# A change to a kernel

A Trainium2 kernel in raw Bass. Each change is traced through the code before it is run; then its result is given, and at the end why.

## The inputs

From the reference program:

~~~python
D_MODEL = 1024
BATCH = 1
SEQ = 2048
DEPTH = 1
DEC_BATCH = 8
DEC_SEQ = 1
PAST_LEN = 4096
PAGE_SIZE = 128
GLA_HEADS = 4
GLA_DV = D_MODEL // 2 // GLA_HEADS
GLA_DK = GLA_DV // 2
GLA_WIDTH = GLA_HEADS * GLA_DV
GLA_KWIDTH = GLA_HEADS * GLA_DK
GLA_RANK = 16
GLA_TAU = 16.0
GLA_CHUNK = 64
SWA_HEADS = 8
SWA_HD = 64
SWA_KV_HEADS = 2
SWA_GROUP = SWA_HEADS // SWA_KV_HEADS
SWA_WIDTH = SWA_HEADS * SWA_HD
SWA_KVWIDTH = SWA_KV_HEADS * SWA_HD
WINDOW = 128
MIX_WIDTH = GLA_WIDTH + SWA_WIDTH
EPS = 1e-6
NEG_INF = -1e30
SPLITS = (GLA_KWIDTH, GLA_KWIDTH, GLA_WIDTH, GLA_WIDTH, GLA_RANK,
          SWA_WIDTH, SWA_KVWIDTH, SWA_KVWIDTH, SWA_WIDTH)
IN_WIDTH = sum(SPLITS)
SPLIT_POINTS = [int(o) for o in np.cumsum(SPLITS)[:-1]]
kernel_name = "hymba_gla_swa_sink_step"
_drawn_inputs = setup_inputs
def setup_inputs(seed: int = 0) -> dict:
    key = jax.random.key(seed)
    ks = jax.random.split(key, 16)
    w_buf = min(WINDOW, PAST_LEN)
    f32 = jnp.float32
    return {
        "x_prompt": jax.random.normal(ks[0], (BATCH, SEQ, D_MODEL), f32),
        "x_sample": jax.random.normal(ks[1], (DEC_BATCH, DEC_SEQ, D_MODEL), f32),
        "state_gla": 0.5 * jax.random.normal(ks[2], (DEPTH, DEC_BATCH, GLA_HEADS, GLA_DK, GLA_DV), f32),
        "cache_win_k": jax.random.normal(ks[3], (DEPTH, DEC_BATCH, w_buf, SWA_KV_HEADS, SWA_HD), f32),
        "cache_win_v": jax.random.normal(ks[4], (DEPTH, DEC_BATCH, w_buf, SWA_KV_HEADS, SWA_HD), f32),
        "norm_in": 1.0 + 0.01 * jax.random.normal(ks[5], (DEPTH, D_MODEL), f32),
        "w_in": jax.random.normal(ks[6], (DEPTH, D_MODEL, IN_WIDTH), f32) * D_MODEL ** -0.5,
        "w_gate_up": jax.random.normal(ks[7], (DEPTH, GLA_RANK, GLA_KWIDTH), f32) * GLA_RANK ** -0.5,
        "b_gate": 0.1 * jax.random.normal(ks[8], (DEPTH, GLA_KWIDTH), f32),
        "gla_norm": 1.0 + 0.01 * jax.random.normal(ks[9], (DEPTH, GLA_DV), f32),
        "attn_sinks": 0.5 * jax.random.normal(ks[10], (DEPTH, SWA_HEADS), f32),
        "w_out": jax.random.normal(ks[11], (DEPTH, MIX_WIDTH, D_MODEL), f32) * MIX_WIDTH ** -0.5,
        "norm_f": 1.0 + 0.01 * jax.random.normal(ks[12], (D_MODEL,), f32),
    }
def setup_inputs(seed=0):
    import zlib
    import numpy as np
    out = dict(_drawn_inputs(seed))
    spreads = {}
    factors = {'norm_in': 3.645, 'gla_norm': 40.334, 'attn_sinks': 64.0, 'norm_f': 33.31}
    for name, (base, spread) in spreads.items():
        noise = np.random.default_rng([zlib.crc32(name.encode()), seed]).standard_normal(out[name].shape)
        drawn = base * np.exp(spread * noise) if base else spread * noise
        out[name] = __import__('jax').numpy.asarray(drawn.astype(out[name].dtype))
    for name, factor in factors.items():
        out[name] = (out[name] * factor).astype(out[name].dtype)
    return out
~~~

## The kernel

This version passes the check below. Parts that the changes do not touch are left out, as marked.

~~~python
from contextlib import ExitStack
import concourse.bass as bass
from concourse import mybir
F32 = mybir.dt.float32
F16 = mybir.dt.float16
BF16 = mybir.dt.bfloat16
I32 = mybir.dt.int32
ALU = mybir.AluOpType
ACT = mybir.ActivationFunctionType
AX = mybir.AxisListType
P = 128
D = 1024
DT = D // P
# ... lines 14 to 18 left out
HG, DK, DV = 4, 64, 128
# ... lines 20 to 23 left out
GROUPS = [("gqk", 512), ("sq", 512), ("sklow", 272), ("gv", 512), ("gg", 512), ("sg", 512)]
# ... lines 25 to 75 left out
class Ring:
    def __init__(self, banks, full, freed, filled):
        self.banks, self.full, self.freed = banks, full, freed
        self.filled = [(name, n) for name, n, _ in filled]
        count = {who: 0 for who in freed}
# ... lines 81 to 85 left out
    def bank(self, name, t):
        return self.banks[self.place[name, t.n] % 2]
    def wait_full(self, eng, name, t):
        eng.wait_ge(self.full, self.place[name, t.n] + 1)
    def wait_freed(self, eng, name, t):
        who, rank = self.release[name, t.n]
        eng.wait_ge(self.freed[who], rank)
    def wait_free(self, eng, name, t):
        i = self.place[name, t.n]
        if i >= 2:
            before, n = self.filled[i - 2]
            self.wait_freed(eng, before, Tile(n))
def on_pe(n):
    return n in (0, NT - 1)
# ... lines 100 to 104 left out
def hymba_step_kernel(nc, xT_d, xq_d, xsT_d, xs_d, w_d, gin_d, gout_d, wgu_d, bg_d, sink_d, normf_d, normfT_d,
                      state_d, kcT_d, vc_d, sinks_s_d, ident_d, tri_d, lvl_d, leafscan_d, band_d, older_d, window_d,
                      y_d, ys_d, Sp_d, kp_d, vp_d, Ss_d, ksT_d, vs_d):
    with ExitStack() as ctx:
# ... lines 109 to 124 left out
        gv = sb("gla_v", [P, 2, HG * DV])
# ... lines 126 to 168 left out
        window = gv[:, 1, 0:P]
        z_squares = gv[0:RANK, 1, P:P + HG * DK]
# ... lines 171 to 195 left out
        amax = sb("row_max", [P, 4])
# ... lines 197 to 215 left out
        w_hi_done = sem("w_hi_done")
        w_lo_done = sem("w_lo_done")
        first_in = sem("first_in")
        ones_set = sem("ones_set")
        zeros_set = sem("zeros_set")
        init = sem("init_done")
        scored = sem("score_scale")
        reader = {"bc": "dve", "gqk": "act", "sq": "dve", "sklow": "dve", "gv": "act", "gg": "act", "sg": "act"}
        pj_filled = [(u, n, reader[u]) for u, n in (
            ("bc", 0), ("sklow", 0), ("bc", 1), ("gqk", 0), ("sq", 0), ("sklow", 1), ("gv", 0), ("gqk", 1), ("sq", 1),
            ("gv", 1), ("gg", 0), ("sg", 0), ("gg", 1), ("sg", 1), ("bc", 2), ("gqk", 2))]
        for n in range(1, NT - 1):
            pj_filled += [(u, n + ahead, reader[u]) for u, ahead in (
                ("bc", 2), ("sq", 1), ("sklow", 1), ("gv", 1), ("gg", 1), ("sg", 1), ("gqk", 2))]
        pj_filled += [(u, NT, who) for u, who in (
            ("kt", "act"), ("sklow", "act"), ("low", "act"), ("z", "dve"),
            ("gates", "act"), ("sq", "act"), ("kv0", "dve"), ("kv1", "dve"), ("sc", "act"),
            ("kv2", "dve"), ("pT", "dve"), ("kv3", "dve"), ("o", "dve"), ("pv", "dve"), ("ss", "dve"),
            ("y", "dve"), ("hs", "dve"))]
# ... lines 235 to 245 stand in the diff
            if on_pe(n):
                tr_filled += [("og0", n, "dve"), ("og1", n, "dve")]
        tr_filled += [("SU", NT - 1, "dve")]
        tr = Ring(banks[4:6], sem("turn_full"), {"act": sem("turn_freed_act"), "dve": sem("turn_freed_dve")}, tr_filled)
        low_turned = sem("first_low_turned")
        ident_half = sem("ident_half_made")
        cleared = sem("stacks_cleared")
        z_summed = sem("gate_weight_squares_summed")
        z_dve = sem("gate_scale_steps")
        z_split = sem("gate_weight_split")
# ... lines 256 to 259 left out
        dve_u = Events(sem("dve_norm"), ["ms", "n0", "n1", "rstd", "diag", "lo"])
# ... lines 261 to 278 left out
        dve_o = Events(sem("dve_out"), ["sg", "amw", "oms", "on0", "on1", "orstd", "gg", "am", "amc", "rsc", "rscs", "gsc0",
# ... lines 280 to 288 left out
        smp = {"act": Events(sem("sample_act"), ["az", "ez", "l1", "a", "es", "oln", "oexp", "hln", "hexp"]),
               "dve": Events(sem("sample_dve"), [
                   "ns", "mz", "la", "kT", "mx", "nm", "den", "rden", "pn", "sq", "n0", "n1", "rstd", "on", "gg", "am", "amc", "rsc", "rscs", "og", "hi", "lo",
# ... lines 292 to 317 left out
        s_x = wpart(DT * NS).rearrange("p (d b) -> p d b", d=DT)
        s_y = wpart(DT * NS).rearrange("p (d b) -> p d b", d=DT)
        s_h2 = wpart(DT * NS).rearrange("p (d b) -> p d b", d=DT)
        s_on = wpart(7 * NS * HG).rearrange("p (s c) -> p s c", s=7)
        s_am = wpart(6 * NS).rearrange("p (s b) -> p s b", s=6)
        s_hn = wpart(6 * NS).rearrange("p (s b) -> p s b", s=6)
        s_sink = sb("sample_sinks", [NS * 8, 2])
        s_knew = sb("sample_k_new", [P, NS])
        s_vnew_t = sb("sample_v_new", [NS, P])
        s_vnew = s_vnew_t[:, :]
# ... lines 328 to 333 stand in the diff
            return 16 * (2 * (t.n - 1) + u // 2 + 1)
        def s_state(b):
            return s_states_at[b // (NS // 2)][:, b % (NS // 2)]
        def head(u, i):
            return (u // 2 * 2 + i) * KVH + u % 2
        def w_slice(g, w_in, w_out):
            if g < len(GROUPS):
                return w_in[:, :, COL[GROUPS[g][0]]:COL[GROUPS[g][0]] + GROUPS[g][1]]
            c = (g - len(GROUPS)) * D // OUT_GROUPS
            return w_out[:, :, c:c + D // OUT_GROUPS]
# ... lines 344 to 366 left out
        def _(sp):
# ... lines 368 to 415 left out
            def turn_rows(t):
                at_ring.wait_full(sp, "y1", t + -1)
# ... lines 418 to 429 left out
            def body(t):
# ... lines 431 to 447 left out
                if t.n == NT - 2:
# ... lines 449 to 452 left out
                    pj.wait_full(sp, "sq", t + 2)
                    sp.dma_start(s_kT, kcT_d).then_inc(kT_in, 16)
                    sp.dma_start(s_v[0:P - 1], vc_d).then_inc(v_in, 16)
                    pj.wait_freed(sp, "sklow", t + 2)
# ... lines 457 to 485 left out
        def _(pe):
# ... lines 487 to 493 left out
            def bc(t):
                n = t.tokens
                pj.wait_free(pe, "bc", t)
                dve_u.wait(pe, "diag", t)
                nc.tensor.matmul(pj.bank("bc", t)[:, 0:n], ones[0:n, :].broadcast_to([n, P]), diag[0:n, 0:n],
                                 start=True, stop=True).then_inc(pj.full, 1)
# ... lines 500 to 513 left out
            def proj_rest(t, name, d0, d1=DT):
                mm = rows(t, pj.bank(name, t), 0, COL[name], 512, d0, d1)
                if d1 == DT:
                    mm.then_inc(pj.full, 1)
# ... lines 518 to 544 left out
            def proj(t, name, d1=DT, between={}):
                if t.static and t.off <= 1:
                    i = PREP.index([g for g, _ in GROUPS].index(name))
                    pe.wait_ge(w_lo_done, i + 1)
                pj.wait_free(pe, name, t)
                dve_u.wait(pe, "lo", t)
                bank = pj.bank(name, t)
                if name in ("gqk", "sq"):
                    for f in range(4):
                        mm = features(t, bank, f * P, COL[name] + f * P, 1)
                        for step, i in between.get(f, ()):
                            step(i)
                elif name == "sklow":
                    features(t, bank, 0, COL[name], 1)
                    mm = rows(t, bank, P, COL[name] + P, P + RANK)
                else:
                    mm = rows(t, bank, 0, COL[name], 512, 0, d1)
                if d1 == DT:
# ... lines 563 to 570 stand in the diff
                    if not (t.static and t.off == 0):
                        win_kept.wait(pe, "win", t + -1)
                for i in range(2):
# ... lines 574 to 586 stand in the diff
                act_w.wait(pe, f"p{u}", t)
                bank = tr.bank(name, t)
                for i in range(2):
                    tp = nc.tensor.transpose(bank[:, i * P:i * P + P], PR[:, u % 2, i, :], ident[:, :])
                tp.then_inc(tr.full, 1)
            def values(t, u):
                if u == 0:
                    if t.static and t.off == 0:
                        pe.wait_ge(z_taken, 1)
                    else:
                        dve_o.wait(pe, "sg", t + -1)
# ... lines 598 to 608 left out
            def turn_low(t):
                tr.wait_free(pe, "glT", t)
                pj.wait_freed(pe, "sklow", t + 1)
                nc.tensor.transpose(tr.bank("glT", t).bitcast(F16)[0:STACK, 0:P], glow16[:, 1 - t.p, :],
                                    ident16[:, :]).then_inc(tr.full, 1)
            def gate_up(t):
# ... lines 615 to 620 left out
                mm.then_inc(tr.full, 1)
            def first_turn_low():
                pj.wait_freed(pe, "sklow", Tile(0))
# ... lines 624 to 633 left out
            def leaf_scores(t):
                for h in range(2):
                    at_ring.wait_free(pe, f"leaf{h}", t)
                dve_g.wait(pe, "leaf", t)
                for f in range(FT):
                    for h in range(2):
                        r = h * DK
                        mm = nc.tensor.matmul(at_ring.bank(f"leaf{h}", t)[:, f * P:f * P + P],
                                              EX[r:r + DK, S_LEAFK, f, :], QL[r:r + DK, f, :], start=True, stop=True)
                        if f == FT - 1:
                            mm.then_inc(at_ring.full, 1)
            def level_scores(t, name, l0):
                at_ring.wait_free(pe, name, t)
                dve_g.wait(pe, "QF", t)
                bank = at_ring.bank(name, t)
# ... lines 649 to 653 left out
                mm.then_inc(at_ring.full, 1)
            def turn_keys(t):
# ... lines 656 to 659 left out
                tp.then_inc(tr.full, 1)
            def gla_out(t):
                if not (t.static and t.off == 0):
                    dve_o.wait(pe, "gg", t + -1)
                    tr.wait_freed(pe, "SU", t + -1)
                at_ring.wait_freed(pe, "L2", t)
                pj.wait_freed(pe, "gv", t)
# ... lines 667 to 672 left out
                for h in range(HG):
                    mm = nc.tensor.matmul(accG[:, h * DV:h * DV + DV], AT[:, h, :],
                                          gv[:, t.p, h * DV:h * DV + DV], start=False, stop=h == HG - 1,
                                          skip_group_check=True)
                mm.then_inc(pe_o.sem, 1)
            def state_update(t):
# ... lines 679 to 681 left out
                for h in range(HG):
                    r, f = DK * (h % 2), h // 2
                    mm = nc.tensor.matmul(bank[r:r + DK, f * DV:f * DV + DV], KST[:, h * DK:h * DK + DK],
                                          gv[:, t.p, h * DV:h * DV + DV], start=True, stop=True)
                mm.then_inc(tr.full, 1)
            def turn_out(t, g):
# ... lines 688 to 695 left out
                tp.then_inc(tr.full, 1)
            def out_proj(t, g, d0=0, d1=DT):
                n = t.tokens
                name = f"y{g}"
                if d0 == 0:
                    at_ring.wait_free(pe, name, t)
                if g == 0 and d0 == 0:
                    if on_pe(t.n):
# ... lines 704 to 709 left out
                mm = split_product(at_ring.bank(name, t)[0:n, :],
                                   [(ogT_hi[:, f, 0:n], ogT_lo[:, f, 0:n], wo_hi[:, f, c:c + 512], wo_lo[:, f, c:c + 512])
                                    for f in range(d0, d1)], start=d0 == 0, stop=d1 == DT)
                if d1 == DT:
                    mm.then_inc(at_ring.full, 1)
# ... lines 715 to 718 left out
            def s_turn_low():
                bank = s_begin("low")
                pj.wait_freed(pe, "sklow", S)
                nc.tensor.transpose(bank[0:RANK, 0:NS], glow[:, :], ident[0:NS, 0:NS]).then_inc(pj.full, 1)
            def s_gate_up():
# ... lines 724 to 728 left out
                mm.then_inc(pj.full, 1)
            def s_turn_keys():
                bank = s_begin("kt")
                pj.wait_freed(pe, "gqk", S)
                for f in range(FT):
                    tp = nc.tensor.transpose(bank[0:NS, f * P:f * P + P], gk[:, S.p, f, 0:NS], ident[:, :])
                tp.then_inc(pj.full, 1)
            def s_scores():
                bank = s_begin("sc")
                pj.wait_freed(pe, "sq", S)
# ... lines 739 to 742 left out
                mm.then_inc(pj.full, 1)
            def s_outer(r):
# ... lines 745 to 747 left out
                for b in range(2):
                    for h in range(HG):
                        c, o = (2 * b + h // 2) * DV, DK * (h % 2)
                        mm = nc.tensor.matmul(bank[o:o + DK, c:c + DV], s_km[r][:, b, h * DK:h * DK + DK],
                                              gv[0:NS, S.p, h * DV:h * DV + DV], start=True, stop=True)
                mm.then_inc(pj.full, 1)
            def s_turn_probs():
                bank = s_begin("pT")
                after(pe, "dve_pn")
                nc.tensor.transpose(bank[:, 0:NS * 8], s_p, ident[0:NS * 8, 0:NS * 8]).then_inc(pj.full, 1)
            def s_values():
# ... lines 759 to 763 left out
                mm.then_inc(pj.full, 1)
            def s_gates(f0, f1):
                bank = s_begin("gates") if f0 == 0 else pj.bank("gates", S)
                mm = features(S, bank, f0 * NS, COL["gg"] + f0 * P, f1 - f0, step=NS)
                if f1 == DT:
                    mm.then_inc(pj.full, 1)
            def s_gv(d0, d1):
                if d0 == 0:
                    dve_o.wait(pe, "gg", S + -2)
                mm = rows(S, accG, 0, COL["gv"], 512, d0, d1)
                if d1 == DT:
                    mm.then_inc(s_gv_full, 1)
            def s_gla_out(b0, b1):
# ... lines 777 to 786 left out
                if b1 == NS:
                    mm.then_inc(pj.full, 1)
            def s_sum(name, step, src):
                bank = s_begin(name)
                after(pe, step)
                nc.tensor.matmul(bank[:, 0:src.shape[1]], ones[:, :].broadcast_to([P, P]), src, start=True, stop=True
                                 ).then_inc(pj.full, 1)
            def s_out_proj():
# ... lines 795 to 801 left out
                mm.then_inc(pj.full, 1)
# ... lines 803 to 809 left out
            bc(Tile(0))
# ... lines 811 to 814 left out
            proj(Tile(0), "sklow")
            bc(Tile(1))
            gram(2)
            bound(2)
            proj(Tile(0), "gqk", between={1: [(gram, 3)]})
            bound(3)
            proj(Tile(0), "sq", between={0: [(gram, 4)], 2: [(bound, 4)]})
            proj(Tile(1), "sklow")
            gram(5)
            proj(Tile(0), "gv", 2)
            bound(5)
            proj_rest(Tile(0), "gv", 2)
            first_turn_low()
            gram(6)
            proj(Tile(1), "gqk", between={0: [(bound, 6)], 1: [(gram, 7)], 2: [(bound, 7)]})
            pe.wait_ge(init, 1)
            scores(Tile(0), 0)
            proj(Tile(1), "sq", between={0: [(first_gate_up, ())]})
            def body(t):
                nxt = t + 1
                early = t.static and t.off == 0
                if early:
                    turn_probs(t, 0)
                    turn_probs(t, 1)
                    scores(t, 1)
                    proj(nxt, "gv")
                    proj(t, "gg")
                    values(t, 0)
                    values(t, 1)
                    leaf_scores(t)
                    turn_probs(t, 2)
                    turn_probs(t, 3)
                    proj(t, "sg")
                    values(t, 2)
                    level_scores(t, "L1", 0)
                    values(t, 3)
                    level_scores(t, "L2", 2)
                    turn_keys(t)
# ... lines 853 to 860 stand in the diff
                    values(t, 0)
                    values(t, 1)
                    proj_rest(nxt, "gv", 4)
                    level_scores(t, "L1", 0)
                    level_scores(t, "L2", 2)
                    turn_keys(t)
                    turn_low(t)
                    values(t, 2)
                    values(t, 3)
                proj(nxt, "gg", 3)
                gate_up(t)
                gla_out(t)
                state_update(t)
                proj_rest(nxt, "gg", 3)
                if early:
                    proj(nxt, "sg", 5)
                    turn_out(t, 0)
                    turn_out(t, 1)
                    proj_rest(nxt, "sg", 5)
                    out_proj(t, 0, 0, 5)
                    bc(t + 2)
                    out_proj(t, 0, 5)
                    out_proj(t, 1)
                    proj(t + 2, "gqk")
                else:
                    proj(nxt, "sg")
                    proj(t + 2, "gqk")
# ... lines 888 to 891 left out
            scores(t, 0)
            s_turn_keys()
            proj(S, "sklow")
# ... lines 895 to 897 left out
            scores(t, 1)
# ... lines 899 to 914 left out
            level_scores(t, "L1", 0)
            level_scores(t, "L2", 2)
# ... lines 917 to 919 left out
            proj(S, "sq")
# ... lines 921 to 942 left out
        def _(act):
# ... lines 944 to 953 left out
            def split_u(t):
                n = t.tokens
                pj.wait_freed(act, "bc", t)
                if not (t.static and t.off < 2):
                    pj.wait_full(act, "sg", t + -2)
                nc.scalar.copy(u_hi[:, t.p, :, 0:n], xT[:, :, 0:n]).then_inc(act_u.sem, 1)
            def take_qk(t):
                n = t.tokens
                pj.wait_full(act, "gqk", t)
                bank = pj.bank("gqk", t)[:, :].rearrange("p (f c) -> p f c", f=4)
                nc.scalar.activation(gq[:, t.p, :, 0:n], bank[:, 0:2, 0:n], ACT.Identity, scale=invq[:, 0:1])
                nc.scalar.activation(gk[:, t.p, :, 0:n], bank[:, 2:4, 0:n], ACT.Identity,
                                     scale=inv[:, 0:1]).then_inc(pj.freed["act"], 1)
            def take_sq(t):
                n = t.tokens
                pj.wait_full(act, "sq", t)
                bank = pj.bank("sq", t)[:, :].rearrange("p (f c) -> p f c", f=4)
                if t.sample:
                    after(act, "pool_qsz")
                    for h in range(KVH):
                        r = h * HD
                        q = nc.scalar.activation(s_qs[r:r + HD].rearrange("p (b c) -> p b c", b=NS)[
                            :, :, GRP * h:GRP * h + GRP], bank[r:r + HD, :, 0:n].rearrange("p f b -> p b f"),
                            ACT.Identity, scale=invq[r:r + HD, 1:2])
                    q.then_inc(pj.freed["act"], 1)
                else:
                    nc.scalar.activation(q16[:, t.p, 0], bank, ACT.Identity, scale=V_UNIT).then_inc(act_q.sem, 1)
            def take_gate(t, g):
                n, name = t.tokens, ("gg", "sg")[g]
                pj.wait_full(act, name, t)
                if g == 0 and t.n > 0:
                    if on_pe(t.n - 1):
# ... lines 986 to 988 left out
                if g == 1 and t.n > 0 and not on_pe(t.n - 1):
                    dve_o.wait(act, "gsc1", t + -1)
                nc.scalar.activation(gates[0:n, g * 512:g * 512 + 512], pj.bank(name, t)[0:n, :], ACT.Silu,
                                     scale=inv[0:n, 4 + g:5 + g]).then_inc(pj.freed["act"], 1)
            def take_gv(t):
                pj.wait_full(act, "gv", t)
                nc.scalar.activation(gv[:, t.p, :], pj.bank("gv", t)[:, :], ACT.Identity, scale=inv[:, 3:4]
                                     ).then_inc(pj.freed["act"], 1)
            def take_low(t):
                tr.wait_full(act, "glT", t)
                nc.scalar.copy(glT16[:, :], tr.bank("glT", t).bitcast(F16)[0:STACK, 0:P]).then_inc(tr.freed["act"], 1)
# ... lines 1000 to 1011 left out
                nc.scalar.activation(EX[:, 1], EX[:, 1], ACT.Ln, bias=1.0).then_inc(act_g.sem, 1)
            def decays(t):
                dve_g.wait(act, "scan", t)
                nc.scalar.activation(EX[:, S_INTER], bsum[:, :, :], ACT.Exp, scale=1 / TAU)
                nc.scalar.activation(dec[:, :].unsqueeze(2), bsum[:, :, P - 1:P], ACT.Exp, scale=1 / TAU)
                pool_g.wait(act, "leaf", t)
                nc.scalar.activation(EX[:, S_LEAFK], EX[:, S_LEAFQ], ACT.Exp, scale=-1 / TAU)
                nc.scalar.activation(EX[:, S_LEAFQ], EX[:, S_LEAFQ], ACT.Exp, scale=1 / TAU).then_inc(act_g.sem, 1)
                pool_g.wait(act, "D", t)
# ... lines 1021 to 1027 stand in the diff
                                             bias=wst[:, 0, k:k + 1], accum_out=wst[:, 1, k:k + 1])
                e.then_inc(act_w.sem, 1)
            def probs_hi(t, u):
                tr.wait_full(act, f"pt{u}", t)
                if u >= 2:
                    pe_pv.wait(act, f"pv{u - 2}", t)
                elif not (t.static and t.off == 0):
                    pe_pv.wait(act, f"pv{u + 2}", t + -1)
                nc.scalar.activation(PT[:, u % 2, 0, 0], tr.bank(f"pt{u}", t)[:, 0:2 * P].rearrange(
                    "p (h c) -> p h c", h=2), ACT.Identity, scale=P_TOP).then_inc(act_p.sem, 1)
            def rows_hi(t, u):
                if prob_unit(t, u) > 2:
                    act.wait_ge(pr_turned[u % 2], turned_count(t, u) - 16)
                act_w.wait(act, f"p{u}", t)
                nc.scalar.activation(pr16[:, u % 2, 0], PR[:, u % 2], ACT.Identity, scale=P_TOP
                                     ).then_inc(act_p.sem, 1)
            def sink_term(t):
                dve_w.wait(act, "esi", t)
                nc.scalar.activation(wst[:, 2, :], wst[:, 2, :], ACT.Exp).then_inc(act_w.sem, 1)
            def take_kst(t):
                tr.wait_full(act, "KST", t)
                nc.scalar.copy(KST[:, :], tr.bank("KST", t)[:, 0:2 * P]).then_inc(tr.freed["act"], 1)
# ... lines 1050 to 1071 left out
            def final_square(t):
                n = t.tokens
                at_ring.wait_freed(act, "y1", t)
# ... lines 1075 to 1093 left out
            def s_take_gv():
                act.wait_ge(s_gv_full, 1)
                nc.scalar.activation(gv[0:NS, S.p, :], accG[0:NS, :], ACT.Identity, scale=inv[0:NS, 3:4]
                                     ).then_inc(s_gv_taken, 1)
            def s_take_kt():
                pj.wait_full(act, "kt", S)
                nc.scalar.copy(s_kt, pj.bank("kt", S)[0:NS, 0:HG * DK]).then_inc(pj.freed["act"], 1)
            def s_take_kv():
                pj.wait_full(act, "sklow", S)
                bank = pj.bank("sklow", S)
                nc.scalar.activation(glow[:, :], bank[0:NS, 2 * P:2 * P + RANK], ACT.Identity, scale=inv[0:NS, 2:3])
                nc.scalar.activation(s_knew[:, :], bank[:, 0:NS], ACT.Identity, scale=inv[:, 2:3])
                nc.scalar.activation(s_vnew, bank[0:NS, P:2 * P], ACT.Identity, scale=inv[0:NS, 2:3]
                                     ).then_inc(pj.freed["act"], 1)
            def s_low():
                pj.wait_full(act, "low", S)
                nc.scalar.copy(glT[:, :], pj.bank("low", S)[0:RANK, 0:NS]).then_inc(pj.freed["act"], 1)
            def s_take_gates():
# ... lines 1112 to 1114 left out
                nc.scalar.activation(s_gates[:, 4:8], bank[:, 4:8], ACT.Silu, scale=inv[:, 5:6]
                                     ).then_inc(pj.freed["act"], 1)
# ... lines 1117 to 1127 left out
            def s_probs():
                after(act, "dve_nm")
                s_step(s_st[:, 3:4], s_sink[:, 0:1], ACT.Exp, bias=s_st[:, 1:2])
                nc.scalar.activation(s_p, pj.bank("sc", S)[0:NS * 8, 0:P], ACT.Exp, bias=s_st[:, 1:2],
                                     accum_out=s_st[:, 4:5]).then_inc(pj.freed["act"], 1)
# ... lines 1133 to 1145 left out
            for i in range(NG):
# ... lines 1147 to 1153 left out
                if i == 3:
                    take_sq(Tile(0))
# ... lines 1156 to 1160 left out
            def body(t):
                nxt = t + 1
                early = t.static and t.off == 0
                if early:
                    probs(t, 0)
                    probs(t, 1)
                    log_gate(t)
                    take_sq(nxt)
                    act.wait_ge(w_lo_done, NG)
                    probs_hi(t, 0)
                    probs_hi(t, 1)
                    decays(t)
                    take_gv(nxt)
                    probs(t, 2)
                    probs(t, 3)
# ... lines 1176 to 1191 stand in the diff
                    nc.scalar.preload_act_table_set(LOG_EXP_SET)
                else:
                    take_gv(nxt)
                take_kst(t)
                take_low(t)
                if early:
                    square_rows(t + 2)
                head_norm(t)
                log_gate(nxt)
                if early:
# ... lines 1202 to 1207 left out
                take_gate(nxt, 0)
                take_gate(nxt, 1)
                nc.scalar.preload_act_table_set(LOG_EXP_SET)
                decays(nxt)
                if early:
# ... lines 1213 to 1226 left out
            probs(t, 0)
            probs(t, 1)
# ... lines 1229 to 1233 left out
            probs(t, 2)
            probs(t, 3)
            sink_term(t)
# ... lines 1237 to 1243 left out
            take_sq(S)
# ... lines 1245 to 1253 left out
        def _(dve):
            V = nc.vector
            def rsqrt_step(ev, names, a, y0, tmp, y, t, gain=1.0):
                V.tensor_tensor(tmp, y0, y0, ALU.mult).then_inc(ev.sem, 1)
# ... lines 1258 to 1261 left out
                V.scalar_tensor_tensor(out=y, in0=tmp, scalar=1.5 * gain, in1=y0, op0=ALU.add,
# ... lines 1263 to 1268 left out
            def norm_x(t):
# ... lines 1270 to 1272 left out
                if not (t.static and t.off == 0):
                    pj.wait_full(dve, "bc", t + -1)
                V.tensor_scalar(diag[0:n, 0:n], ident[0:n, 0:n], s[:, 5:6], None, ALU.mult).then_inc(dve_u.sem, 1)
            def scale_u(t):
                n = t.tokens
                dve.wait_ge(xT_in, (t.n + 1) * 16)
                pj.wait_full(dve, "bc", t)
                for d in range(DT):
                    u = V.scalar_tensor_tensor(out=xT[:, d, 0:n], in0=xT[:, d, 0:n], scalar=ugain[:, d:d + 1],
                                               in1=pj.bank("bc", t)[:, 0:n], op0=ALU.mult, op1=ALU.mult)
                u.then_inc(pj.freed["dve"], 1)
# ... lines 1284 to 1288 left out
            def take_kv(t):
                pj.wait_full(dve, "sklow", t)
                bank = pj.bank("sklow", t)
                k = k16[:, t.p]
                V.tensor_scalar(k[:, 0, P:2 * P], bank[:, 0:P], V_UNIT, None, ALU.mult).then_inc(dve_k.sem, 1)
                V.tensor_scalar(vf[:, t.p, :], bank[:, P:2 * P], V_UNIT, None, ALU.mult)
                if t.static and t.off == NT - 1:
                    V.tensor_scalar(k_last, bank[:, 0:P], inv[:, 2:3], None, ALU.mult)
                g = glow16[:, t.p]
                low = bank[:, 2 * P:2 * P + RANK]
                V.tensor_scalar(g[:, 0:RANK], low, V_UNIT, None, ALU.mult).then_inc(dve_k.sem, 1)
                V.tensor_scalar(g[:, 64:STACK], low, V_UNIT, None, ALU.mult)
                dve_k.wait(dve, "kh", t)
                V.scalar_tensor_tensor(out=k[:, 1, P:2 * P], in0=bank[:, 0:P], scalar=V_UNIT,
                                       in1=k[:, 0, P:2 * P], op0=ALU.mult, op1=ALU.subtract)
                dve_k.wait(dve, "gh", t)
                V.scalar_tensor_tensor(out=g[:, 32:32 + RANK], in0=low, scalar=V_UNIT, in1=g[:, 0:RANK],
                                       op0=ALU.mult, op1=ALU.subtract).then_inc(pj.freed["dve"], 1)
            def split_v(t):
                v = v16[:, t.p]
                pj.wait_freed(dve, "sklow", t)
# ... lines 1310 to 1316 left out
            def take_sq(t):
                act_q.wait(dve, "qh", t)
                V.scalar_tensor_tensor(out=q16[:, t.p, 1], in0=pj.bank("sq", t)[:, :].rearrange(
                    "p (f c) -> p f c", f=GRP), scalar=V_UNIT, in1=q16[:, t.p, 0], op0=ALU.mult, op1=ALU.subtract
                                       ).then_inc(pj.freed["dve"], 1)
            def take_z(t):
# ... lines 1323 to 1327 left out
                z.then_inc(tr.freed["dve"], 1)
# ... lines 1329 to 1368 left out
            def assemble_leaves(t):
                for h in range(2):
                    at_ring.wait_full(dve, f"leaf{h}", t)
                    V.tensor_tensor(heads_of(h), at_ring.bank(f"leaf{h}", t)[:, 0:FT * P].rearrange(
                        "p (f c) -> p f c", f=FT), bcast(leafmask[:, :], 1, FT), ALU.mult
                                    ).then_inc(at_ring.freed["dve"], 1)
            def assemble_levels(t):
                at_ring.wait_freed(dve, "leaf1", t)
                at_ring.wait_full(dve, "L1", t)
                lv = at_ring.bank("L1", t)[:, :].rearrange("p (l h c) -> p l h c", l=2, h=HG)
                V.tensor_copy(AT[0:64, :, 64:128], lv[0:64, 0])
                V.tensor_copy(AT[0:32, :, 32:64], lv[0:32, 1, :, 0:32])
                V.tensor_copy(AT[64:96, :, 96:128], lv[64:96, 1, :, 32:64]).then_inc(at_ring.freed["dve"], 1)
                at_ring.wait_freed(dve, "L1", t)
                at_ring.wait_full(dve, "L2", t)
# ... lines 1384 to 1389 left out
                masked_copy(t, 3).then_inc(at_ring.freed["dve"], 1)
            def heads_of(h):
                return AT.rearrange("p (f h) c -> p f h c", h=2)[:, :, h, :]
            def masked_copy(t, l):
                s = LEVELS[l]
                return V.copy_predicated(
                    AT.rearrange("p h (b c) -> p h b c", c=2 * s)[:, :, :, s:2 * s],
                    bcast(lvlmask[:, l, :].bitcast(I32).rearrange("p (b c) -> p b c", c=s), 1, HG),
                    at_ring.bank("L2", t)[:, (l - 2) * 256:(l - 1) * 256].rearrange(
                        "p (h b c) -> p h b c", h=HG, c=s))
            def update_state(t):
                tr.wait_full(dve, "SU", t)
                bank = tr.bank("SU", t)
                for h in range(HG):
                    r, f = DK * (h % 2), h // 2
                    s = S_bd[r:r + DK, f, h % 2, :]
                    up = V.scalar_tensor_tensor(out=s, in0=s, scalar=dec[r:r + DK, f:f + 1],
# ... lines 1407 to 1419 stand in the diff
                dve_w.wait(dve, f"m{u}", t)
                V.tensor_copy(wst[:, 3, u:u + 1], nsink[:, u:u + 1])
                for i in range(2):
# ... lines 1423 to 1429 stand in the diff
                    "p (h c) -> p h c", h=2), scalar=P_TOP, in1=PT[:, u % 2, 0, 0], op0=ALU.mult, op1=ALU.subtract
                                       ).then_inc(tr.freed["dve"], 1)
                tr.wait_freed(dve, f"pt{u}", t)
                V.tensor_tensor(PT[:, u % 2, 1].rearrange("p l h c -> p (l h) c"),
                                PT[:, u % 2, 0].rearrange("p l h c -> p (l h) c"), bcast(older16[:, :], 1, 4),
                                ALU.mult).then_inc(dve_p.sem, 1)
            def rows_lo(t, u):
                act_p.wait(dve, f"h{u}", t)
                V.scalar_tensor_tensor(out=pr16[:, u % 2, 1], in0=PR[:, u % 2], scalar=P_TOP, in1=pr16[:, u % 2, 0],
                                       op0=ALU.mult, op1=ALU.subtract).then_inc(pr_split, 1)
            def mask_older(t, u):
                dve.wait_ge(pr_turned[u % 2], turned_count(t, u))
                V.tensor_tensor(PT[:, u % 2, 1].rearrange("p l h c -> p (l h) c"),
# ... lines 1443 to 1449 stand in the diff
                V.tensor_tensor(wst[:, 4, :], wst[:, 1, :], wst[:, 2, :], ALU.add).then_inc(dve_w.sem, 1)
                dve_w.wait(dve, "den", t)
                V.reciprocal(wst[:, 5, :], wst[:, 4, :]).then_inc(dve_w.sem, 1)
            def gate_window(t):
                n = t.tokens
                pool_w.wait(dve, "gs", t)
                pe_pv.wait(dve, "pv3", t)
                V.scalar_tensor_tensor(out=gates[0:n, 512:1024], in0=accS[0:n, :], scalar=vsc[0:n, :],
                                       in1=gates[0:n, 512:1024], op0=ALU.mult, op1=ALU.mult).then_inc(dve_o.sem, 1)
                dve_o.wait(dve, "sg", t)
# ... lines 1460 to 1465 left out
            def gate_gla(t):
# ... lines 1467 to 1470 left out
                pj.wait_freed(dve, "gg", t)
                for h in range(HG):
                    g = gates[0:n, h * DV:h * DV + DV]
                    gg = V.scalar_tensor_tensor(out=g, in0=accG[0:n, h * DV:h * DV + DV], scalar=o[:, 5, h:h + 1],
                                                in1=g, op0=ALU.mult, op1=ALU.mult)
                gg.then_inc(dve_o.sem, 1)
            def scale_rows(t):
                n = t.tokens
                a = amax[0:n]
                dve_o.wait(dve, "gg", t)
# ... lines 1481 to 1489 left out
                for g in range(2):
                    c = slice(g * 512, g * 512 + 512)
                    if on_pe(t.n):
# ... lines 1493 to 1500 left out
            def take_out(t, g):
# ... lines 1502 to 1504 left out
                V.tensor_tensor(ogT_lo[:, 4 * g:4 * g + 4, 0:n], bank[:, :, 0:n], ogT_hi[:, 4 * g:4 * g + 4, 0:n],
                                ALU.subtract).then_inc(tr.freed["dve"], 1)
            def residual(t, groups=range(OUT_GROUPS)):
# ... lines 1508 to 1510 left out
                for g in groups:
                    at_ring.wait_full(dve, f"y{g}", t)
                    x = xres[0:n, g * 512:g * 512 + 512]
                    V.scalar_tensor_tensor(out=x, in0=at_ring.bank(f"y{g}", t)[0:n, :], scalar=isc[0:n, g:g + 1],
                                           in1=x, op0=ALU.mult, op1=ALU.add).then_inc(at_ring.freed["dve"], 1)
# ... lines 1516 to 1576 left out
            def s_freed(ins):
                ins.then_inc(pj.freed["dve"], 1)
# ... lines 1579 to 1589 left out
            def s_window():
                dve.wait_ge(kT_in, 16)
                pj.wait_freed(dve, "sklow", S)
# ... lines 1593 to 1696 left out
            scale_u(Tile(0))
# ... lines 1698 to 1707 left out
            take_kv(Tile(0))
# ... lines 1709 to 1711 left out
            scale_u(Tile(1))
# ... lines 1713 to 1718 left out
            for i in range(3, NG):
                if i == NG - 1:
                    dve.wait_ge(w_lo_done, i)
                    row_max(Tile(0), 0)
                    row_max(Tile(0), 1)
# ... lines 1724 to 1727 left out
                if i < NG - 1:
                    if i < NG - 2:
                        square_sum(i + 1)
                    if i == 4:
                        take_kv(Tile(1))
# ... lines 1733 to 1741 left out
                if i == 3:
                    take_sq(Tile(0))
# ... lines 1744 to 1753 left out
            def body(t):
                nxt = t + 1
                early = t.static and t.off == 0
                if early:
                    sums(t)
                    take_sq(nxt)
                    take_pt(t, 0)
                    take_pt(t, 1)
                    row_max(t, 2)
                    row_max(t, 3)
                    sink_steps(t)
                    dve.wait_ge(init, 2)
                    factors(t)
                    take_pt(t, 2)
                    take_pt(t, 3)
                    assemble_leaves(t)
                    denominators(t)
# ... lines 1771 to 1795 stand in the diff
                    mean_square(t + 2)
                gate_window(t)
                mean_heads(t)
                update_state(t)
                gate_gla(t)
                scale_rows(t)
                if early:
                    take_out(t, 0)
                    take_out(t, 1)
                    norm_x(t + 2)
                sums(nxt)
                if early:
                    scale_u(t + 2)
                    split_u(t + 2)
                    factors(nxt)
# ... lines 1811 to 1813 left out
                else:
                    split_v(nxt)
                    if t.n != NT - 2:
                        factors(nxt)
# ... lines 1818 to 1825 left out
            row_max(t, 0)
            row_max(t, 1)
# ... lines 1828 to 1831 left out
            row_max(t, 2)
            row_max(t, 3)
            sink_steps(t)
            s_take_z()
            assemble_leaves(t)
            denominators(t)
# ... lines 1838 to 1871 left out
        def _(pool):
# ... lines 1873 to 1882 left out
            def gates_over_sums(t):
                dve_w.wait(pool, "rden", t)
                pj.wait_freed(pool, "sg", t)
# ... lines 1886 to 1912 left out
            pj.wait_freed(pool, "gqk", S)
# ... lines 1914 to 1931 left out
            pj.wait_full(pool, "sq", S)
# ... lines 1933 to 1939 left out
def _columns():
    import numpy as np
    heads = np.concatenate([np.arange(HD) + HD * (GRP * kv + f) for f in range(GRP) for kv in range(KVH)])
    gq, gk, gv, gg, low, sq, sk, sv, sg = np.split(
        np.arange(IN_W), np.cumsum([256, 256, 512, 512, 16, 512, 128, 128]))
    return [np.concatenate([gq, gk]), sq[heads], np.concatenate([sk, sv, low]), gv, gg, sg[heads]], heads
def kernel(**inputs):
# ... lines 1947 to 1964 left out
    for i, s in enumerate(LEVELS):
        pair = np.arange(P // 2) // s
        lvl[:, i] = (tok[:, None] // (2 * s) == pair[None, :]) & (tok[:, None] % (2 * s) < s)
# ... lines 1968 to 2018 left out
~~~

## The check

Each version is built for the chip and then run in the instruction-level simulator with its race detector on. The run must end, and the outputs must be finite and agree with the reference within bounds. A version can fail by a data race, a semaphore race, a deadlock, NaN or inf, wrong values, a read of memory that it has not written, or a refusal by the build. The simulator fills memory that was never written with NaN and refuses most reads of bytes that still belong to an earlier tile. The race detector takes semaphore waits and drains, with what follows from them, as order. Queue order serves between TensorE's matmuls and transposes, except in the row-tile case below; on another engine it does not order a compute instruction's write after an earlier compute instruction's read, whatever the distance. It also counts as data races, when nothing orders them, two engines on one PSUM bank and 32-partition quadrant, reads included; two matmuls from different row tiles of one tiling mode into one bank and quadrant; and two Pool instructions in which different Q7 cores both read or both write the same 16 partitions, the cores being counted from each operand's start partition. A wait on an engine's compute instruction covers its earlier compute instructions. Most reads of SBUF or PSUM bytes last written under another tensor's name are refused, padding included.

## Change 1, to the kernel above

~~~diff
--- before.py
+++ after.py
@@ -235,11 +235,14 @@
         pj = Ring(banks[0:2], sem("proj_full"), {"act": sem("proj_freed_act"), "dve": sem("proj_freed_dve")}, pj_filled)
         at_ring = Ring(banks[2:4], sem("attn_full"), {"dve": sem("attn_freed_dve")},
                        [(u, n, "dve") for n in range(NT) for u in (
-                           "s0", "s1", "s2", "s3", "leaf0", "leaf1", "L1", "L2", "y0", "y1")])
+                           "s0", "s1", "s2", "s3", "leaf0", "leaf1", "L1", "L2", "y0", "y1")
+                        if on_pe(n) or u not in ("s2", "s3")])
         tr_filled = []
         for n in range(NT):
             if on_pe(n):
                 tr_filled += [(f"pt{u}", n, "dve") for u in range(4)]
+            else:
+                tr_filled += [("s2", n, "dve"), ("s3", n, "dve")]
             tr_filled += [("KST", n, "act")]
             if n < NT - 1:
                 tr_filled += [("glT", n, "act"), ("z", n, "dve"), ("SU", n, "dve")]
@@ -328,6 +331,8 @@
         def after(eng, step):
             who, name = step.split("_")
             smp[who].wait(eng, name, Tile(0))
+        def score_ring(t, u):
+            return at_ring if u < 2 or on_pe(t.n) else tr
         def prob_unit(t, u):
             return 4 * (t.n - 1) + u + 1
         def turned_count(t, u):
@@ -563,8 +568,9 @@
                     mm.then_inc(pj.full, 1)
             def scores(t, pair):
                 units = [f"s{2 * pair + h}" for h in range(KVH)]
+                ring = score_ring(t, 2 * pair)
                 for name in units:
-                    at_ring.wait_free(pe, name, t)
+                    ring.wait_free(pe, name, t)
                 if pair == 0:
                     pj.wait_freed(pe, "sq", t)
                     pj.wait_freed(pe, "sklow", t)
@@ -574,13 +580,14 @@
                     for step, (lq, lk) in enumerate(((0, 0), (0, 1), (1, 0))):
                         for h, name in enumerate(units):
                             r = h * HD
-                            mm = nc.tensor.matmul(at_ring.bank(name, t)[:, i * 2 * P:(i + 1) * 2 * P],
+                            mm = nc.tensor.matmul(ring.bank(name, t)[:, i * 2 * P:(i + 1) * 2 * P],
                                                   q16[r:r + HD, t.p, lq, 2 * pair + i, :], k16[r:r + HD, t.p, lk, :],
                                                   start=step == 0, stop=step == 2)
                             if i == 1 and step == 2:
-                                mm.then_inc(at_ring.full, 1)
-            def first_scores(t):
+                                mm.then_inc(ring.full, 1)
+            def both_scores(t):
                 scores(t, 0)
+                scores(t, 1)
             def turn_probs(t, u):
                 name = f"pt{u}"
                 tr.wait_free(pe, name, t)
@@ -853,8 +860,7 @@
                     turn_low(t)
                 else:
                     bc(t + 2)
-                    proj(nxt, "sq", between={0: [(first_scores, t)]})
-                    scores(t, 1)
+                    proj(nxt, "sq", between={0: [(both_scores, t)]})
                     proj(nxt, "sklow")
                     proj(nxt, "gv", 4)
                     leaf_scores(t)
@@ -1021,7 +1027,7 @@
                 dve_g.wait(act, "D", t)
                 nc.scalar.activation(EX[:, 0:5], EX[:, 0:5], ACT.Exp, scale=1 / TAU).then_inc(act_g.sem, 1)
             def probs(t, u):
-                at_ring.wait_freed(act, f"s{u}", t)
+                score_ring(t, u).wait_freed(act, f"s{u}", t)
                 for i in range(2):
                     k = head(u, i)
                     e = nc.scalar.activation(PR[:, u % 2, i, :], PR[:, u % 2, i, :], ACT.Exp, scale=-1.0,
@@ -1176,16 +1182,14 @@
                     probs_hi(t, 2)
                     probs_hi(t, 3)
                 else:
-                    for u in range(2):
+                    for u in range(4):
                         probs(t, u)
                         rows_hi(t, u)
+                    take_sq(nxt)
                     final_root(t + -1)
-                    take_sq(nxt)
+                sink_term(t)
+                if not early:
                     split_u(t + 2)
-                    for u in range(2, 4):
-                        probs(t, u)
-                        rows_hi(t, u)
-                sink_term(t)
                 if early:
                     take_gate(t, 0)
                     take_gate(t, 1)
@@ -1407,13 +1411,14 @@
                                                 in1=bank[r:r + DK, f * DV:f * DV + DV], op0=ALU.mult, op1=ALU.add)
                 up.then_inc(tr.freed["dve"], 1)
             def row_max(t, u):
-                at_ring.wait_full(dve, f"s{u}", t)
+                ring = score_ring(t, u)
+                ring.wait_full(dve, f"s{u}", t)
                 if u >= 2 and on_pe(t.n):
                     tr.wait_full(dve, f"pt{u - 2}", t)
                 elif u < 2 and t.n > 0 and on_pe(t.n - 1):
                     tr.wait_full(dve, f"pt{u + 2}", t + -1)
                 first = 1 if t.static and t.off == 0 else 0
-                bank = at_ring.bank(f"s{u}", t)[:, :].rearrange("p (h c) -> p h c", h=2)
+                bank = ring.bank(f"s{u}", t)[:, :].rearrange("p (h c) -> p h c", h=2)
                 V.tensor_copy(wst[:, 3, u:u + 1], nsink[:, u:u + 1])
                 V.copy_predicated(bank[:, :, P:2 * P], bcast(older[:, :].bitcast(I32), 1, 2), bank[:, :, 0:P]
                                   ).then_inc(dve_w.sem, 1)
@@ -1423,7 +1428,7 @@
                     k = head(u, i)
                     m = V.tensor_tensor_reduce(PR[:, u % 2, i, :], bank[:, i, P:2 * P], band[:, first], nsig[:, :],
                                                nsink[:, k:k + 1], ALU.add, ALU.min, wst[:, 0, k:k + 1])
-                m.then_inc(at_ring.freed["dve"], 1)
+                m.then_inc(ring.freed["dve"], 1)
             def take_pt(t, u):
                 act_p.wait(dve, f"h{u}", t)
                 V.scalar_tensor_tensor(out=PT[:, u % 2, 0, 1], in0=tr.bank(f"pt{u}", t)[:, 0:2 * P].rearrange(
@@ -1443,7 +1448,7 @@
                                 PT[:, u % 2, 0].rearrange("p l h c -> p (l h) c"), bcast(older16[:, :], 1, 4),
                                 ALU.mult).then_inc(dve_p.sem, 1)
             def sink_steps(t):
-                at_ring.wait_freed(dve, "s3", t)
+                score_ring(t, 3).wait_freed(dve, "s3", t)
                 V.tensor_tensor(wst[:, 2, :], wst[:, 0, :], sink[:, :], ALU.add).then_inc(dve_w.sem, 1)
             def denominators(t):
                 act_w.wait(dve, "es", t)
@@ -1771,25 +1776,25 @@
                 else:
                     row_max(t, 0)
                     row_max(t, 1)
+                    rows_lo(t, 0)
+                    row_max(t, 2)
+                    rows_lo(t, 1)
+                    row_max(t, 3)
                     final_mean(t + -1)
-                    rows_lo(t, 0)
-                    rows_lo(t, 1)
-                    scale_u(t + 2)
                     take_sq(nxt)
-                    row_max(t, 2)
-                    row_max(t, 3)
+                    rows_lo(t, 2)
+                    rows_lo(t, 3)
+                    sink_steps(t)
                     mask_older(t, 0)
                     mask_older(t, 1)
-                    rows_lo(t, 2)
-                    rows_lo(t, 3)
+                    scale_u(t + 2)
+                    take_kv(nxt)
+                    mask_older(t, 2)
+                    mask_older(t, 3)
+                    assemble_leaves(t)
+                    denominators(t)
                     split_u(t + 2)
                     final_scale(t + -1)
-                    take_kv(nxt)
-                    assemble_leaves(t)
-                    sink_steps(t)
-                    denominators(t)
-                    mask_older(t, 2)
-                    mask_older(t, 3)
                 assemble_levels(t)
                 take_z(t)
                 if early:
~~~

### Trace

1. The hunks in order.
 - Ring lists: `s2`, `s3` leave `at_ring` for middle tiles and join `tr_filled` (banks 4:6) ahead of `KST`.
 - `score_ring` picks the ring.
 - PE `scores` uses that ring, and `both_scores` replaces `first_scores`.
 - PE middle body: both score pairs run after feature 0 of `proj(nxt, "sq")`.
 - ACT `probs` waits on the chosen ring. The ACT middle body runs four `probs`/`rows_hi` pairs, then `take_sq(nxt)`, `final_root`, `sink_term`, `split_u(t + 2)`.
 - DVE `row_max` and `sink_steps` use the chosen ring.
 - The DVE middle body is reordered. Among other moves, `take_sq(nxt)` now precedes `scale_u(t + 2)`, and `take_kv` follows.

2. `tr` places.
 - Tile 0 fills pt0..pt3, KST, glT, z, SU, og0, og1, which are places 0..9.
 - Tile 1 fills s2=10, s3=11, KST=12, glT=13, z=14, SU=15. Each middle tile takes six, so s2 is always on the first bank and s3 on the second.
 - The PE order in a middle trip is both scores, `turn_keys`, `turn_low`, `gate_up`, `state_update`. That is the fill order.
 - DVE frees s2, s3 (`row_max` 2, 3), then z (`take_z`), then SU (`update_state`). ACT frees KST, then glT. Both match fill order, so every rank on this ring means what it names.

3. Can `scores(t, 1)` hang on `tr`?
 - At t=1, s2 waits for og0(0) and s3 for og1(0), both freed by `take_out` in DVE's body of tile 0.
 - At t=2, s2 waits for z(1) and s3 for SU(1). `take_z(1)` and `update_state(1)` come before DVE's `row_max(2, 0)`, and their producers come earlier on PE.
 - KST(t) waits for s2 freed, before `turn_keys`, with nothing circular. This closes.

4. `at_ring` in the middle: s0, s1, leaf0, leaf1, L1, L2, y0, y1, eight per tile, so parity holds.
 - leaf0 follows s0 and leaf1 follows s1 on the same banks. `leaf_scores` therefore waits for `row_max` 0 and 1, which DVE does first.
 - DVE frees s0, s1, leaf0, leaf1, L1, L2 in order. This closes.

5. PR slots: `row_max(t, 2)` rewrites `PR[:, 0]` after unit 0.
 - ACT's read in `rows_hi(t, 0)` is covered: `rows_lo(t, 0)` has `act_p.wait(dve, f"h{u}", t)` and is issued before `row_max(t, 2)`.
 - DVE's own read in `rows_lo` is covered by `dve_w.wait(dve, f"m{u}", t)`. It waits on a later DVE instruction, and such a wait covers earlier ones, before the reduce writes PR.
 - Unit 3 after unit 1 is the same.
 - `pr16[:, 0]` is rewritten by `rows_hi(t, 2)` behind `pr_turned`. This closes.

6. Do ACT and DVE wait in a ring?
 - DVE `take_sq(nxt)` waits for ACT `take_sq(nxt)`, which stands after `rows_hi(t, 3)`. That needs `row_max` 3 and `pr_turned` from `rows_lo` 0 and 1, all earlier on DVE.
 - ACT `sink_term` needs `sink_steps`, which follows DVE `take_sq`; ACT's `take_sq` is already past. `mask_older(t, 2)` comes after the units that feed it. No cycle shows in the printed lines.

7. Now the `pj` ring, whose list the change leaves alone. For a middle n it is `("bc", 2), ("sq", 1), ("sklow", 1), ("gv", 1), ("gg", 1), ("sg", 1), ("gqk", 2)`.
 - `reader` gives bc, sq and sklow to DVE. One semaphore, `proj_freed_dve`, counts all three.
 - `wait_freed` reads `who, rank = self.release[name, t.n]`, then `eng.wait_ge(self.freed[who], rank)`. The lines that build `release` are left out. Its inputs are the list and `count = {who: 0 for who in freed}`, so the rank is the running count in list order.
 - The prologue agrees. List order for DVE is bc0, sklow0, bc1, sq0, sklow1, sq1. DVE issues `scale_u(0)`, `take_kv(0)`, `scale_u(1)`, `take_sq(0)` at i=3, `take_kv(1)` at i=4, `take_sq(1)` in the body.

8. The ranks by hand for t=1.
 - Frees before this trip are bc0, sklow0, bc1, sq0, sklow1, sq1, bc2, seven in all. So bc(3) has rank 8, sq(2) rank 9, sklow(2) rank 10.
 - Old DVE order was `scale_u(3)`, `take_sq(2)`, `take_kv(2)`, giving 8, 9, 10.
 - New order is `take_sq(2)` → 8, then `rows_lo` 2 and 3, `sink_steps`, `mask_older` 0 and 1, `scale_u(3)` → 9, `take_kv(2)` → 10.
 - Value 8, which names bc(3) as read, is now reached by `take_sq(2)`.

9. Who trusts 8? PE's `proj(nxt, "sklow")` runs `pj.wait_free(pe, "sklow", t)`.
 - sklow(2) is two places after bc(3), so it shares its bank and waits for bc(3) freed: 8.
 - It then waits `dve_u.wait(pe, "lo", t)` for tile 2, met by an earlier split. Neither names `scale_u(3)`.
 - PE therefore writes sklow(2) into the bank while DVE's `scale_u(3)` has yet to read `pj.bank("bc", t)[:, 0:n]`. `scale_u` itself only waits for the loaded `xT` and the bc fill.
 - `features` writes the bank's columns from 0 on all partitions, over what `scale_u` reads. The Trainium skill's page on PSUM says hardware does not arbitrate between two engines on one bank and quadrant, so only the semaphore could separate them.

10. A second victim: ACT `split_u(3)` runs `pj.wait_freed(act, "bc", t)`, again 8, then copies `xT[:, :, 0:n]`.
 - ACT's preceding `sink_term` waits for `esi`, which DVE raises before `mask_older` and `scale_u(3)`. The in-place write of `xT` by `scale_u(3)` is thus unordered with ACT's read.
 - By contrast, gv(2) waits for sq(2) freed, 9, which comes with `scale_u(3)`, after the true release. It is late but harmless.

11. Could this show as a semaphore race or a hang instead? DVE alone increments that semaphore in program order and nothing clears it, so one fixed increment meets each wait. The total reaches every awaited rank, so no wait starves for want of an increment, and step 6 saw no cycle in the printed lines. Wrong values would follow, but the unordered accesses are met first, in the first middle tile.

12. The ring move traces clean. The fault is the swap of `take_sq(nxt)` and `scale_u(t + 2)` against a shared release count, and it holds on any schedule because no printed wait orders the accesses. The forecast is a data race in trip t=1: PE's sklow matmuls against DVE's read of the bc bank, or ACT's read of `xT` against `scale_u`.

Verdict before the run: it fails with a data race (chance of passing: 4 in 100).

### Result

The version failed with a data race.

~~~text
PsumBankConflict: PSUM bank conflict (core 0): PE WRITE(bank0) and the earlier DVE READ(bank0) both use PSUM bank 0, partitions 0-31, and nothing orders them: the earlier instruction is DVE instruction #332 and engine PE is only synchronized with DVE instructions through #326.
Prior Instruction I-11771 : DVE TensorScalarPtr wait:S[proj_full]>=17 out=[dt.float32@xT_set:[[1024, 128], [1, 128]]] in=[dt.float32@xT_set:[[1024, 128], [1, 128]], dt.float32@u_gain_set:[[8, 128], [1, 1]], dt.float32@bank0_set:[[512, 128], [1, 128]]] op0=AluOpType.mult reverse0=False op1=AluOpType.mult reverse1=False apply_transpose=False is_tensor_scalar_addr=False is_scalar_tensor_tensor=True is_tensor_tensor_scan=False negate_second_output=False 
Current Instruction I-1926 :  PE Matmult wait:S[dve_norm]>=18 out=[dt.float32@bank0_set:[[512, 128], [1, 128]]] in=[dt.float16@u_hi_set:[[2048, 128], [1, 128]], dt.float16@w_in_hi_lo_set+1024:[[45312, 128], [1, 128]]] start_tensor_calc=True stop_tensor_calc=False tile_size=(128, 128) tile_position=(0, 0) 
~~~

## Trying a fix

Step 9 found this fault. The prior instruction is `scale_u(t + 2)` reading bank0 behind `proj_full` 17. The current one is PE's sklow matmul, which waits on `dve_norm` 18. DVE #332 against #326 is the early rank from `take_sq(nxt)`. Step 10's `xT` hazard shares that cause.

~~~diff
--- before.py
+++ after.py
@@ -1782,4 +1782,5 @@
                     row_max(t, 3)
                     final_mean(t + -1)
+                    scale_u(t + 2)
                     take_sq(nxt)
                     rows_lo(t, 2)
@@ -1788,5 +1789,4 @@
                     mask_older(t, 0)
                     mask_older(t, 1)
-                    scale_u(t + 2)
                     take_kv(nxt)
                     mask_older(t, 2)
~~~

DVE frees bc, sq, sklow again in list order, so rank 8 covers every `scale_u(3)` read and write of the bank and `xT`, for PE and ACT alike. `scale_u` needs only its bc fill and the loaded `xT`; PE fills bc at the head of the trip, so no new cycle appears. The remaining risk is a second fault among the regrouped score units, hidden behind this first error, most likely in left-out SP waits. Chance of passing: 82 in 100.

The patched version passed the check.

The pass confirms that restoring DVE's bc, sq, sklow order closes the reported conflict; no run tested the `xT` hazard alone, and the patched version was not run on a chip. It cures the fault and adds no wait. It gives up the later place of `scale_u(t + 2)`, now ahead of `rows_lo` 2 and 3. Moving `take_sq(nxt)` down between `scale_u(t + 2)` and `take_kv(nxt)` would restore the same order, untried.

## Why change 1 failed

A rank on `proj_freed_dve` names a unit only while DVE frees units in the order of `pj_filled`. The rule is read from the printed part of `Ring`; the lines that build `release` are left out. Before the change, the order `scale_u`, `take_sq`, `take_kv` protected these lines. A chip could go wrong too: the Trainium skill's PSUM page says colliding reads mostly return wrong data, and PE could overwrite the bc values before they are read.

The trace in hindsight. The forecast was right. Step 8 decided it, by setting ranks 8, 9, 10 against the new DVE order, and step 9 named the pair that the message reports. Step 7 noted that the lines building `release` are left out; the failure and the pass of the patched version both support its reading. Steps 5 and 6 lean on `pr_turned` increments that are not printed; the patched version keeps those waits and passes. The second hazard, in step 10, follows from the printed lines, but the message reports only the PSUM conflict. The patched version lacks it, because rank 8 is again raised by `scale_u(3)` itself.

To carry over. When a change reorders one engine's reads of a ring whose releases share one counting semaphore, recount the ranks. Where that reader frees its units in another order than the fill list, a wait can pass on another unit's release before the unit it names is read, and is then safe only if some other wait orders the two accesses.
